# A change to a kernel

A Trainium2 kernel in raw Bass. Each change is traced through the code before it is run; then its result is given, and at the end why.

## The inputs

From the reference program:

~~~python
D_MODEL = 1024
BATCH = 1
SEQ = 512
DEPTH = 1
HEAD_DIM = 64
A_HEADS = D_MODEL // 128
B_HEADS = D_MODEL // 256
C_HEADS = D_MODEL // 256
A_DIM = A_HEADS * HEAD_DIM
B_DIM = B_HEADS * HEAD_DIM
C_DIM = C_HEADS * HEAD_DIM
D_MIX = A_DIM + B_DIM + C_DIM
IN_SPLITS = (A_DIM, A_DIM, A_DIM, A_HEADS, 2 * B_DIM, B_DIM, B_HEADS, B_HEADS, B_DIM, C_DIM, C_DIM, C_DIM, C_DIM)
IN_WIDTH = 3 * A_DIM + A_HEADS + 4 * B_DIM + 2 * B_HEADS + 4 * C_DIM
Q_BLOCK = 128
MLSTM_CHUNK = 64
HGRN_CHUNK = 16
MLSTM_CONV = 4
FFN_CONV = 3
D_FF = ((8 * D_MODEL // 3 + 255) // 256) * 256
EPS = 1e-6
ROPE_THETA = 10000.0
NORM_EPS = 1e-6
DIFF_HEADS = 4
DIFF_HEAD_DIM = 64
DIFF_V_DIM = 2 * DIFF_HEAD_DIM
DIFF_WIDTH = DIFF_HEADS * DIFF_V_DIM
DIFF_QK_COLS = DIFF_HEADS * 2 * DIFF_HEAD_DIM
MLA_HEADS = 4
MLA_NOPE = 128
MLA_ROPE = 64
MLA_V = 128
MLA_Q_RANK = 384
MLA_KV_RANK = 256
MLA_WIDTH = MLA_HEADS * MLA_V
IN_COLS = sum(SPLIT_SIZES)
_drawn_inputs = setup_inputs
def setup_inputs(seed=0):
    out = dict(first_inputs(seed))
    for name, value in second_inputs(seed + 1).items():
        if name != "x":
            out[name + "_2"] = value
    return out
def setup_inputs(seed=0):
    import zlib
    import numpy as np
    out = dict(_drawn_inputs(seed))
    spreads = {}
    factors = {'a_q_g': 5.184,
     'a_k_g': 5.099,
     'out_g': 4.174,
     'norm_ffn_g': 4.647,
     'ffn_conv_b': 4.396,
     'norm_in_2': 3.403,
     'diff_lambda_q1_2': 43.584,
     'diff_lambda_q2_2': 8.0,
     'diff_lambda_k2_2': 8.0,
     'diff_subln_2': 22.538,
     'mla_q_norm_2': 8.0,
     'mla_kv_norm_2': 8.0,
     'diff_lambda_k1_2': 8.0}
    for name, (base, spread) in spreads.items():
        noise = np.random.default_rng([zlib.crc32(name.encode()), seed]).standard_normal(out[name].shape)
        drawn = base * np.exp(spread * noise) if base else spread * noise
        out[name] = __import__('jax').numpy.asarray(drawn.astype(out[name].dtype))
    for name, factor in factors.items():
        out[name] = (out[name] * factor).astype(out[name].dtype)
    return out
~~~

## The kernel

This version passes the check below. Parts that the changes do not touch are left out, as marked.

~~~python
from contextlib import ExitStack
import numpy as np
import concourse.bass as bass
from concourse import mybir
F32 = mybir.dt.float32
F32R = mybir.dt.float32r
BF16 = mybir.dt.bfloat16
I32 = mybir.dt.int32
ACT = mybir.ActivationFunctionType
ALU = mybir.AluOpType
AX = mybir.AxisListType
P = 128
T = 512
NB = T // P
D = 1024
KD = D // P
HD = 64
AH, BH, CH = 8, 4, 4
LC = 16
NC = T // LC
DFF = 2816
FT = DFF // P
FHALF = (12, FT - 12)
HSLOT = 14
EPS = 1e-6
NEG = -1e30
LAMBDA_INIT = 0.2
MLA_SCALE = 192.0 ** -0.5
SLOT = 2048
KIB = 1024
OFF_AQ, OFF_AK, OFF_AV, OFF_AF, OFF_BQK, OFF_BV, OFF_BI, OFF_BF, OFF_BO, OFF_CQ, OFF_CF, OFF_CI, OFF_CG, _ = (
    int(v) for v in np.cumsum([0, 512, 512, 512, 8, 512, 256, 4, 4, 256, 256, 256, 256, 256]))
OFF_DQ, OFF_DK, OFF_DV, OFF_DG, OFF_CQ2, OFF_CKV, OFF_KR, OFF_MG, OFF_GD, OFF_GM, _ = (
    int(v) for v in np.cumsum([0, 512, 512, 512, 512, 384, 256, 64, 512, 1024, 1024]))
PCOL = {}
# ... lines 36 to 40 left out
NPC = sum(n for _, n in PCOL.values())
CCOL = {}
# ... lines 43 to 45 left out
NCC = sum(n for _, n in CCOL.values())
def constant_table():
    t = np.zeros((P, NCC), np.float32)
    r, c = np.arange(P)[:, None], np.arange(P)[None, :]
    def put(name, value):
        at, n = CCOL[name]
        t[:value.shape[0], at:at + n] = value
# ... lines 53 to 65 left out
    put("freq", np.tile(freq, 4)[:, None].astype(np.float32))
# ... lines 67 to 69 left out
def two_blocks(nc, x_d, w_in_d, b_in_d, w_gate_d, w_out_d, w_up_d, w_down_d, pos_d, w_in2_d, lam_d, w_uq_d, w_ukv_d,
               w_pd_d, w_pm_d, w_out2_d, g_mix_d, g_fin_d, par_d, con_d, out_d):
    ctx = ExitStack()
    with ctx:
        base = 1152
        def sb(name, shape, dt, kib):
            return nc.alloc_sbuf_tensor_at(name, shape, dt, offset=base + int(round(kib * KIB)))
        def sem(name):
            return ctx.enter_context(nc.semaphore(name))
# ... lines 79 to 98 left out
        ya_var, ya_rs, ya_n, ya_hi, ys_hi, y_lo = (sem(n) for n in ("ya_var", "ya_rs", "ya_n", "ya_hi", "ys_hi", "y_lo"))
# ... lines 100 to 116 left out
        tile_done = sem("tile_done")
# ... lines 118 to 121 left out
        hH = sb("act_hi", [P, KD, T], F32R, 64)
        hL = sb("act_lo", [P, KD, T], F32R, 80)
# ... lines 124 to 129 left out
        M = 104
# ... lines 131 to 135 left out
        U = sb("U", [P, HD, NC], F32, M)
# ... lines 137 to 164 left out
        PM = [sb(f"PM{i}", [P, 1280], F32, M + 5 * i) for i in range(2)]
# ... lines 166 to 174 left out
        xres = sb("xres", [P, NB, D], F32, M + 76.5)
# ... lines 176 to 225 left out
        ring = [ctx.enter_context(nc.psum_tensor(f"ring{i}", [P, T], F32)) for i in range(2)]
        bank = [ctx.enter_context(nc.psum_tensor(f"bank{i}", [P, T], F32)) for i in range(6)]
        def cc(name, r=slice(0, P)):
            at, n = CCOL[name]
            return con[r, at:at + n]
        def pc(name, i=0, n=1, r=slice(0, P)):
            return par[r, PCOL[name][0] + i:PCOL[name][0] + i + n]
        ident = cc("ident")
        sm_at = [0]
        def sm(n):
            at = sm_at[0]
            sm_at[0] += n
            assert sm_at[0] <= 300
            return small[:, at:at + n]
# ... lines 240 to 260 left out
        chunk_of = {}
        def chunk(name, *areas):
            parts, at = [], 0
            for sources in areas:
                if not isinstance(sources, list):
                    sources = [sources]
                nk, n = sources[0].shape[1], sum(src.shape[2] for src in sources)
                parts.append((at, nk, n, sources))
                at += nk * n
            assert at <= SLOT
            chunk_of[name] = len(chunks)
            chunks.append((name, parts, at))
        tiles = []
        tile_at = {}
        last_use = {}
        def tile(name, of=None):
            tile_at[name] = len(tiles)
            tiles.append(name)
            if of is not None:
                last_use[chunk_of[of]] = len(tiles) - 1
        k_in = w_in_d.rearrange("(k p) n -> p k n", p=P)
        k_out = w_out_d.rearrange("(k p) n -> p k n", p=P)
# ... lines 283 to 287 left out
        k_pd = w_pd_d.rearrange("(k p) n -> p k n", p=P)
        k_pm = w_pm_d.rearrange("(k p) n -> p k n", p=P)
        k_out2 = w_out2_d.rearrange("(k p) n -> p k n", p=P)
        order = []
        def stage(*s):
            order.append(s)
        POOL_GAIN = (1, 2)
        for s in (("x_norm", 0), ("x_norm", 1), ("x", 0), ("x_norm", 2), ("x_norm", 3), ("x", 1), ("x", 2), ("x", 3)):
            for half in range(2):
                if s[0] == "x":
                    stage(*s, half)
            if s[0] == "x_norm":
                stage(*s)
        stage("params")
        def in_chunk(name, at):
            chunk(name, k_in[:, :, at:at + 256])
        for i in range(2):
            chunk(f"c_f{i}", k_in[:, :, OFF_CF + P * i:OFF_CF + P * i + P])
        in_chunk("c_q", OFF_CQ)
        chunk("gates", w_gate_d)
        for i in range(2):
            in_chunk(f"b_qk{i}", OFF_BQK + 256 * i)
        in_chunk("c_g", OFF_CG)
        in_chunk("c_i", OFF_CI)
        in_chunk("b_o", OFF_BO)
        in_chunk("b_v", OFF_BV)
        for kind, at in (("a_q", OFF_AQ), ("a_k", OFF_AK), ("a_v", OFF_AV)):
            for i in range(2):
                in_chunk(f"{kind}{i}", at + 256 * i)
        def in_tile(kind, i, of):
            tile((kind, i), of)
            stage(kind, i)
        att = iter(range(LC - 1, -1, -1))
        in_tile("c_f", 0, "c_f0")
        in_tile("c_f", 1, "c_f1")
        in_tile("c_q", 0, "c_q")
        in_tile("c_q", 1, "c_q")
        stage("hg_begin")
        def attend(n):
            for _ in range(n):
                stage("hg_att", next(att))
        in_tile("gates", 0, "gates")
        attend(2)
        in_tile("b_qk", 0, "b_qk0")
        attend(3)
        in_tile("b_qk", 1, "b_qk0")
        attend(3)
        in_tile("b_qk", 2, "b_qk1")
        attend(3)
        in_tile("b_qk", 3, "b_qk1")
        attend(3)
        in_tile("c_g", 0, "c_g")
        attend(2)
        in_tile("c_g", 1, "c_g")
        stage("gate_math")
        stage("hg_att_out")
        stage("hg_kdT", 0)
        stage("hg_kdT", 1)
        in_tile("c_i", 0, "c_i")
        stage("gate_exp")
        def each(kind, p, parts):
            for i in parts:
                stage(kind, p, i)
# ... lines 351 to 366 left out
        stage("hg_y", 0)
        each("hg_u", 1, (0, 1))
        each("hg_vx", 1, (2, 3))
        stage("conv", 2)
        in_tile("b_v", 1, "b_v")
        each("hg_u", 1, (2, 3))
        each("hg_rep", 1, (0, 1))
        stage("hg_scan", 1)
        stage("conv", 3)
        stage("decay")
        in_tile("a_q", 0, "a_q0")
        stage("conv_act")
        stage("hg_o", 1)
        stage("hg_sq", 1)
        in_tile("a_q", 1, "a_q0")
        stage("hg_y", 1)
        stage("qk_sq", 0)
        rest = [("a_q", 2, "a_q1"), ("a_q", 3, "a_q1")] + [("a_k", i, f"a_k{i // 2}") for i in range(4)]
        rest += [("a_v", i, f"a_v{i // 2}") for i in (0, 2)]
        for i, (kind, t, of) in enumerate(rest):
            in_tile(kind, t, of)
            stage("qk_norm", i)
            if i + 1 < 8:
                stage("qk_sq", i + 1)
            if 1 <= i <= BH:
                stage("ml_o", i - 1)
            if i < BH:
                stage("ml", i)
            if i == BH + 1:
                stage("yb_norm")
        for half in range(2):
            chunk(f"wo_b{half}", k_out[:, 4:8, 512 * half:512 * half + 512])
        for half in range(2):
            chunk(f"wo_a{half}", k_out[:, 0:4, 512 * half:512 * half + 512])
        fox = [(qb, h) for qb in range(NB) for h in range(AH)]
        def attention(name, heads, norm, fill_at):
            n = NB * heads
            for u in range(n + 7):
                if u < n:
                    stage(name + "_s", u)
                if name == "dif" and 1 <= u < n + 1:
                    stage(name + "_c", u - 1)
                if 2 <= u < n + 2:
                    stage(name + "_t", u - 2)
                if 3 <= u < n + 3:
                    stage(name + "_v", u - 3)
                    if (u - 3) % heads == heads - 1:
                        stage(norm + "_n", (u - 3) // heads)
                if u >= 5 and (u - 5) % heads == heads - 1 and (u - 5) // heads < NB:
                    tile((norm, (u - 5) // heads))
                    stage(norm, (u - 5) // heads)
                for f in fill_at.get(u, []):
                    if f[0] in no_tile:
                        stage(*f)
                    elif len(f) == 3:
                        in_tile(*f)
                    else:
                        tile(f)
                        stage(*f)
        no_tile = ("y_split", "gate_act", "lat_t")
        def wo_b(*js):
            return [("wo_b", j, f"wo_b{j // 4}") for j in js]
        attention("fox", AH, "ya", {
            1: [("a_v", 1, "a_v0")], 4: [("a_v", 3, "a_v1")], 5: [("yb", 0), ("yb", 1)], 6: [("y_split", 0)], 7: [("y_split", 1)],
            8: [("y_split", 2)], 9: [("y_split", 3)], 10: wo_b(0), 13: wo_b(1), 17: wo_b(2), 21: wo_b(3), 26: wo_b(4), 34: wo_b(5, 6),
            37: wo_b(7)})
        for j in range(KD):
            tile(("wo_a", j), f"wo_a{j // 4}")
            stage("wo_a", j)
            stage("n_sq", 0, j)
            if j < KD // 2:
                stage("n_split", 0, j)
        stage("n_last", 0)
        for j in range(KD // 2, KD):
            stage("n_split", 0, j)
        def up_pair(c):
            for kind, at in (("gate", 0), ("up", DFF)):
                chunk(f"{kind}{c}", k_up[:, :, at + 256 * c:at + 256 * c + 256])
                for i in (2 * c, 2 * c + 1):
                    tile((kind, i), f"{kind}{c}")
                    stage(kind, i)
                    if (kind, i) == ("gate", 0):
                        stage("n_sum", 0)
        def down_half(half):
            k0, nk = half * FHALF[0], FHALF[half]
            for j in range(KD):
                chunk(f"down{half}{j}", k_down[:, k0:k0 + nk, P * j:P * j + P])
                tile(("down", half, j), f"down{half}{j}")
                stage("down", half, j)
                if (half, j) == (0, 2):
                    stage("rope_tables")
                if half == 1:
                    stage("n_sq", 1, j)
                    stage("n_split", 1, j)
                    if j == KD - 1:
                        stage("n_last", 1)
# ... lines 463 to 468 left out
        def in2_chunk(name, *areas):
            chunk(name, *[[k_in2[:, :, at:at + n] for at, n in area] for area in areas])
        for kind, at in (("dq", OFF_DQ), ("dk", OFF_DK), ("dv", OFF_DV)):
# ... lines 472 to 520 left out
        def upto(name):
            return tile_at[name] + 1
        def bank_free(name):
            return ring_free[tile_at[name] % 2]
        def drains(name):
            return tile_at[name] // 2 + 1
        def at_ring(name):
            return ring[tile_at[name] % 2]
        def v3(ap, b):
            return ap.rearrange("p (a b) -> p a b", b=b)
        def nslot(i, j):
            return (j + KD // 2) % KD if i == 0 else j
        def x_bank(b, half):
            return (ring + bank)[2 * b + half]
        def nrm_bank(n):
            return bank[4 if n >= 1 else 1]
        def score(b):
            return (bank[1][:, 0:T], bank[2][:, 0:T - P], bank[5][:, 0:T - 2 * P], bank[2][:, T - P:T])[b]
        HG = {("u", p, b): p * NB + b for p in range(2) for b in range(NB)}
        block = ctx.enter_context(nc.Block())
        @block.sync
        def _(sp):
# ... lines 543 to 548 left out
            for c, (name, parts, n) in enumerate(chunks):
                if name == "wo_b0":
                    sp.wait_ge(hg_done, 2)
                    sp.dma_start(xres[:], x_b).then_inc(xres_in, 16)
                if c >= 2:
                    sp.wait_ge(split_done, c - 1)
                for at, nk, w, sources in parts:
                    dst = raw[c % 2][:, at:at + nk * w].rearrange("p (k n) -> p k n", k=nk)
                    col = 0
                    for src in sources:
                        sp.dma_start(dst[:, :, col:col + src.shape[2]], src).then_inc(raw_in[c % 2], 16)
                        col += src.shape[2]
                if c == 1:
# ... lines 562 to 576 left out
        def _(pool):
# ... lines 578 to 582 left out
            for c, (name, parts, n) in enumerate(chunks):
                landed[c % 2] += 16 * sum(len(sources) for _, _, _, sources in parts)
                pool.wait_ge(raw_in[c % 2], landed[c % 2])
                if c >= 3:
                    pool.wait_ge(tile_done, last_use[c - 3] + 1)
                pool.tensor_scalar(whi[c % 3][:, 0:n], raw[c % 2][:, 0:n], 1.0, 0.0, ALU.mult, ALU.add).then_inc(hi_done, 1)
                pool.wait_ge(hi_done, c + 1)
                pool.tensor_tensor(wlo[c % 3][:, 0:n], raw[c % 2][:, 0:n], whi[c % 3][:, 0:n].bitcast(F32),
                                   ALU.subtract).then_inc(split_done, 1)
        @block.tensor
        def _(pe):
            def weights(of, part=0):
                c = chunk_of[of]
                at, nk, n, _ = chunks[c][1][part]
                pe.wait_ge(split_done, c + 1)
                return [w[c % 3][:, at:at + nk * n].rearrange("p (k n) -> p k n", k=nk) for w in (whi, wlo)]
            def product(out, pairs, last=True, before=None):
                for n, ((ah, al), (bh, bl)) in enumerate(pairs):
                    if before is not None:
                        before(n)
                    pe.matmul(out, ah, bh, start=(n == 0), stop=False)
                    pe.matmul(out, ah, bl, start=False, stop=False)
                    mm = pe.matmul(out, al, bh, start=False, stop=(last and n == len(pairs) - 1))
                return mm
            def open_bank(name):
                n = tile_at[name]
                if n >= 2:
                    pe.wait_ge(ring_free[n % 2], n // 2)
                return ring[n % 2]
            def channels(name, of, col, acts, nk=KD, part=0, before=None, turn=0):
                out = open_bank(name)
                wh, wl = weights(of, part)
                ah, al = acts
                pairs = [((wh[:, k, col:col + P], wl[:, k, col:col + P]), (ah[:, (k + turn) % KD, :], al[:, (k + turn) % KD, :]))
                         for k in range(nk)]
                product(out[:], pairs, before=before).then_inc(tile_done, 1)
            def tokens(name, of, i, acts):
                out = open_bank(name)
                wh, wl = weights(of)
                ah, al = acts
                for s in range(2):
                    b = 2 * i + s
                    pairs = [((ah[:, k, b * P:b * P + P], al[:, k, b * P:b * P + P]), (wh[:, k, :], wl[:, k, :])) for k in range(KD)]
                    mm = product(out[:, 256 * s:256 * s + 256], pairs)
                mm.then_inc(tile_done, 1)
            def keep_warm(n, out):
                for _ in range(n):
                    pe.matmul(out[:], zeros[:, 0:P], zeros[:], start=True, stop=True)
            pe.wait_ge(zeros_ready, 1)
            keep_warm(15, x_bank(NB - 1, 1))
            act = (hH, hL)
            for s in order:
                kind = s[0]
                if kind == "x":
                    b, half = s[1:]
                    pe.wait_ge(con_in, 16)
                    pe.wait_ge(x_h, b + 1)
                    out = x_bank(b, half)
                    for j in range(4):
                        mm = pe.transpose(out[:, j * P:j * P + P], htok[:, b, (4 * half + j) * P:(4 * half + j + 1) * P], ident)
                    mm.then_inc(x_mm, 1)
                    if half == 1 and b < NB - 1:
                        keep_warm((6, 4, 2)[b], x_bank(NB - 1, 1))
                    elif half == 1:
                        pe.wait_ge(h_lo, 1)
                        keep_warm(10, x_bank(0, 0))
                elif kind in ("c_f", "c_q", "c_g", "b_o", "gates"):
                    def split(k):
                        if k % (KD // 2) == 0:
                            pe.wait_ge(h_lo, 2 * NB - 1 + k // (KD // 2))
                    if kind == "c_f":
                        channels(s, f"c_f{s[1]}", 0, act, before=split if s[1] == 0 else None)
                    else:
                        channels(s, kind, P * s[1], act)
                elif kind in ("b_qk", "a_q", "a_k"):
                    channels((kind, s[1]), f"{kind}{s[1] // 2}", P * (s[1] % 2), act)
                elif kind in ("c_i", "b_v"):
                    tokens((kind, s[1]), kind, s[1], act)
                elif kind == "a_v":
                    tokens((kind, s[1]), f"a_v{s[1] // 2}", s[1] % 2, act)
                elif kind == "gate_cols":
                    pe.wait_ge(gate_rows, 2)
                    for n, src in enumerate((g1, g3)):
                        for b in range(NB):
                            mm = pe.transpose(bank[2][:, 16 * n + 4 * b:16 * n + 4 * b + 4], src[32:36, b * P:b * P + P],
                                              con[32:36, 32:36])
                    mm.then_inc(gate_cols, 1)
                elif kind == "hg_att":
                    j = s[1]
                    n = LC - 1 - j
                    pe.wait_ge(hg_a, n + 1)
                    first = 0 if n == 0 else j
                    row = CCOL["win"][0] + LC - 1 - j
                    for p in range(2):
                        mm = pe.matmul(v3(bank[p][0:64, :], LC)[:, :, first:], con[:, row:row + 64],
                                       v3(Ab[n % 2][:, p, :], LC)[:, :, first:], start=(n == 0), stop=(n == LC - 1))
                    mm.then_inc(hg_a_used, 1)
                elif kind == "hg_kdT":
                    p = s[1]
                    pe.wait_ge(hg_q, 1)
                    for b in range(NB):
                        mm = pe.transpose(bank[4 + p][:, b * P:b * P + P], kd[:, p, 8 * b:8 * b + 8, :], ident)
                    mm.then_inc(hg_kdT_mm, 1)
                elif kind == "hg_rep":
                    p, hh = s[1:]
                    n = 2 * p + hh
                    pe.wait_ge(hg_att_s, 2)
                    if n == 0:
                        pe.wait_ge(gate_cols_out, 1)
                    if n >= 2:
# ... lines 693 to 765 left out
                elif kind == "fox_s":
# ... lines 767 to 779 left out
                    out = bank[u % 2]
                    pe.matmul(out[:, 0:n], qT[r, h // 2, qb * P:qb * P + P], kT[r, h // 2, 0:n], start=True, stop=False)
                    pe.matmul(out[:, 0:n], selb[:, h:h + 1].broadcast_to([P, P]), negB[:, 0:n], start=False, stop=False)
                    pe.matmul(out[:, qb * P:n], identb[:], maskb[:], start=False, stop=True).then_inc(fox_s_mm, 1)
                elif kind == "fox_t":
                    u = s[1]
                    qb, h = fox[u]
                    pe.wait_ge(fox_e, u + 1)
                    if u >= 2:
                        pe.wait_ge(fox_pt, u - 1)
                    for b in range(qb + 1):
                        mm = pe.transpose(bank[2 + u % 2][:, b * P:b * P + P], Pf[u % 2][:, b * P:b * P + P], ident)
                    mm.then_inc(fox_t_mm, 1)
                elif kind == "fox_v":
                    u = s[1]
                    qb, h = fox[u]
                    pe.wait_ge(fox_pt, u + 1)
                    if u == 0:
                        pe.wait_ge(nrm_rs, 10)
                    if qb % 2 == 0 and h % 4 == 0:
                        of = ("a_v", 2 * (h // 4) + qb // 2)
                        pe.wait_ge(bank_free(of), drains(of))
                    if h == 0:
                        if qb >= 2:
                            pe.wait_ge(fox_o_free, qb - 1)
                    for b in range(qb + 1):
                        mm = pe.matmul(bank[4 + qb % 2][:, HD * h:HD * h + HD], PTs[u % 2][:, b * P:b * P + P],
                                       av[:, b, HD * h:HD * h + HD], start=(b == 0), stop=(b == qb))
                    mm.then_inc(fox_v_mm, 1)
                elif kind == "ya":
                    qb = s[1]
                    out = open_bank(("ya", qb))
                    pe.wait_ge(ya_n, qb + 1)
                    for j in range(4):
                        mm = pe.transpose(out[:, j * P:j * P + P], on[:, 2 * j:2 * j + 2, :], ident)
                    mm.then_inc(tile_done, 1)
                elif kind == "wo_b":
                    j = s[1]
                    if j == 0:
                        pe.wait_ge(y_lo, 4)
                        pe.wait_ge(xres_in, 16)
                    out = open_bank(s)
                    wh, wl = weights(f"wo_b{j // 4}")
                    col = P * (j % 4)
                    product(out[:], [((wh[:, k, col:col + P], wl[:, k, col:col + P]), (hH[:, 4 + k, :], hL[:, 4 + k, :])) for k in range(4)],
                            last=False)
                    for b in range(NB):
                        mm = pe.matmul(out[:, b * P:b * P + P], xres[:, b, j * P:j * P + P], ident, start=False, stop=(b == NB - 1))
                    mm.then_inc(tile_done, 1)
                elif kind == "wo_a":
                    j = s[1]
                    if j == 0:
                        pe.wait_ge(y_lo, 4 + NB)
                    channels(s, f"wo_a{j // 4}", P * (j % 4), act, nk=4)
                elif kind == "n_sum":
                    i = s[1]
                    pe.wait_ge(n_acc, (KD - 1) * (i + 1))
                    if i == 0:
                        pe.wait_ge(fox_e, len(fox))
                    pe.matmul(bank[0][:], cc("ones"), sacc[:], start=True, stop=True).then_inc(n_mm, 1)
                elif kind == "rs_col":
                    pe.wait_ge(n_rs, 2)
                    for b in range(NB):
                        mm = pe.matmul(bank[5][:, b:b + 1], rsn[:, b * P:b * P + P], con[:, 0:1], start=True, stop=True)
                    mm.then_inc(col_mm, 1)
                elif kind in ("gate", "up"):
                    def first(k):
                        pe.wait_ge(n_lo, k + 1)
                    channels(s, f"{kind}{s[1] // 2}", P * (s[1] % 2), act, before=first if s == ("gate", 0) else None, turn=KD // 2)
                elif kind == "down":
                    half, j = s[1:]
                    k0, nk = half * FHALF[0], FHALF[half]
                    def first(k):
                        pe.wait_ge(hid_lo, k0 + k + 1)
                    out = open_bank(s)
                    wh, wl = weights(f"down{half}{j}")
                    product(out[:], [((wh[:, k, :], wl[:, k, :]), (hidH[:, (k0 + k) % HSLOT, :], hidL[:, (k0 + k) % HSLOT, :]))
                                     for k in range(nk)], before=first if j == 0 else None).then_inc(tile_done, 1)
                elif kind in ("dq", "dk", "dg", "mg", "gd", "gm"):
                    def first(k):
                        pe.wait_ge(n_lo, KD + k + 1)
                    channels(s, f"{kind}{s[1] // 2}", P * (s[1] % 2), act, before=first if s == ("dq", 0) else None)
                elif kind == "dv":
                    tokens(s, f"dv{s[1] // 2}", s[1] % 2, act)
                elif kind == "lat":
                    i = s[1]
                    channels(s, ("cq0", "cq0", "cq1", "ckv", "ckv")[i], (0, P, 0, 0, P)[i], act)
                elif kind == "kr":
                    channels(s, "cq1", 0, act, part=1)
                elif kind == "lat_norm":
                    which = ((0, 1, 2), (3, 4))[s[1]]
                    out = open_bank(s)
                    pe.wait_ge(lat_sq, which[-1] + 1)
                    for n in which:
                        mm = pe.matmul(out[:], cc("ones"), latS[n][:], start=(n == which[0]), stop=(n == which[-1]))
                    mm.then_inc(tile_done, 1)
                elif kind in ("qn", "qr", "kn"):
# ... lines 877 to 889 left out
                    first = 3 if kind == "kn" else 0
                    product(out[:], [(w, (latH[first + k][:], latL[first + k][:])) for k, w in enumerate(st)]).then_inc(tile_done, 1)
                elif kind == "mv":
                    b = s[1]
# ... lines 894 to 899 left out
                elif kind == "dif_s":
# ... lines 901 to 906 left out
                    for m in range(2):
# ... lines 908 to 910 left out
                        pe.matmul(bank[m][:, 0:n], dq[r, h, qb * P:qb * P + P], dk[r, h, 0:n], start=True, stop=False)
                        pe.matmul(bank[m][:, qb * P:n], identb[:], maskb[:], start=False, stop=True).then_inc(dif_s_mm, 1)
                elif kind == "dif_t":
                    u = s[1]
# ... lines 915 to 944 left out
                elif kind == "mla_s":
# ... lines 946 to 957 left out
                    pe.matmul(out[:, 0:n], qr[r, h // 2, qb * P:qb * P + P], kr[r, 0:n], start=False, stop=False)
                    pe.matmul(out[:, qb * P:n], identb[:], maskb[:], start=False, stop=True).then_inc(mla_s_mm, 1)
                elif kind == "mla_t":
                    u = s[1]
# ... lines 962 to 978 left out
                    def first(k):
                        pe.wait_ge(m_lo, k + 1)
# ... lines 981 to 990 left out
        def _(act):
            steps = [0]
            def step():
                steps[0] += 1
                return steps[0]
            loaded = ["natural_log_exp_and_others"]
            act.preload_act_table_set(loaded[0])
            def A(out, src, func, **more):
                home = {ACT.Exp: "natural_log_exp_and_others", ACT.Ln: "natural_log_exp_and_others", ACT.Silu: "silu_and_others",
                        ACT.Sin: "silu_and_others", ACT.Sigmoid: "sigmoid_and_others"}.get(func)
                if home is not None and home != loaded[0]:
                    loaded[0] = home
                    act.preload_act_table_set(home)
                return act.activation(out, src, func, **more)
            for s in order:
# ... lines 1006 to 1015 left out
                elif kind == "x":
                    b, half = s[1:]
                    act.wait_ge(x_mm, 2 * b + half + 1)
                    A(hH[:, 4 * half:4 * half + 4, b * P:b * P + P], v3(x_bank(b, half)[:], P), ACT.Identity).then_inc(h_hi, 1)
                elif kind == "params":
                    act.wait_ge(par_in, 16)
                    act.wait_ge(lb_d, 1)
                    A(lbe, lbd, ACT.Exp).then_inc(lb_e, 1)
                elif kind == "c_f":
# ... lines 1025 to 1027 left out
                    A(cf[:, p].rearrange("p c t -> p (c t)"), at_ring(s)[:], ACT.Sigmoid, bias=pc("b_cf", p))
                    A(ck[:, p].rearrange("p c t -> p (c t)"), at_ring(s)[:], ACT.Sigmoid, bias=nbcf[:, p:p + 1], scale=-1.0).then_inc(bank_free(s), 1)
                elif kind == "c_q":
                    p = s[1]
                    act.wait_ge(tile_done, upto(s))
                    A(cq[:, p, :, 0:LC], v3(at_ring(s)[:], LC), ACT.Silu, bias=pc("b_cq", p)).then_inc(bank_free(s), 1)
                elif kind == "c_g":
                    act.wait_ge(tile_done, upto(s))
                    A(cg[:, s[1], :], at_ring(s)[:], ACT.Silu, bias=pc("b_cg", s[1])).then_inc(bank_free(s), 1)
                elif kind == "b_o":
                    act.wait_ge(tile_done, upto(s))
                    A(bo[:, s[1], :], at_ring(s)[:], ACT.Sigmoid, bias=pc("b_bo", s[1])).then_inc(bank_free(s), 1)
                elif kind == "gates":
                    act.wait_ge(tile_done, upto(s))
                    A(gz[:], at_ring(s)[0:96, :], ACT.Identity, bias=pc("b_gate", r=slice(0, 96))).then_inc(bank_free(s), 1)
                elif kind == "gate_math":
                    act.wait_ge(bank_free(("gates", 0)), drains(("gates", 0)))
# ... lines 1045 to 1052 left out
                elif kind in ("b_qk", "a_q", "a_k"):
                    i = s[1]
                    dst, b = {"b_qk": (bqk[:, i, 3:T + 3], "b_bqk"), "a_q": (qT[:, i, :], "b_aq"), "a_k": (kT[:, i, :], "b_ak")}[kind]
                    act.wait_ge(tile_done, upto(s))
                    A(dst, at_ring(s)[:], ACT.Identity, bias=pc(b, i)).then_inc(bank_free(s), 1)
                elif kind == "hg_att_out":
                    act.wait_ge(hg_a_used, LC)
# ... lines 1060 to 1073 left out
                elif kind in ("hg_sq", "qk_sq"):
# ... lines 1075 to 1081 left out
                    else:
                        src = (qT if i < 4 else kT)[:, i % 4, :]
                        of = ("a_q" if i < 4 else "a_k", i % 4)
                        act.wait_ge(bank_free(of), drains(of))
                    A(scr[n % 2][:], src, ACT.Square).then_inc(nrm_sq, 1)
                elif kind in ("hg_y", "qk_norm"):
# ... lines 1088 to 1119 left out
                elif kind == "ya":
                    qb = s[1]
                    act.wait_ge(bank_free(s), drains(s))
                    A(hH[:, 0:4, qb * P:qb * P + P], yt[:], ACT.Identity).then_inc(ya_hi, 1)
                elif kind == "y_split":
                    i = s[1]
                    src = (bo if i < 2 else cg)[:, i % 2, :]
                    if i == 0:
                        act.wait_ge(bank_free(("yb", 0)), drains(("yb", 0)))
                        act.wait_ge(bank_free(("yb", 1)), drains(("yb", 1)))
                        act.wait_ge(hg_done, 2)
                        act.wait_ge(tile_done, upto(("a_v", 3)))
                    A(hH[:, 4 + i, :], src, ACT.Identity).then_inc(ys_hi, 1)
                elif kind == "wo_b":
                    j = s[1]
                    act.wait_ge(tile_done, upto(s))
                    A(xT[:, j, :], at_ring(s)[:], ACT.Identity).then_inc(bank_free(s), 1)
                elif kind == "n_sq":
                    i, j = s[1:]
# ... lines 1139 to 1144 left out
                elif kind == "n_split":
                    i, j = s[1:]
                    if i == 0 and j == KD // 2:
                        act.wait_ge(tile_done, upto(("wo_a", KD - 1)))
                    A(hH[:, nslot(i, j), :], xT[:, j, :], ACT.Identity, scale=pc(("g_ffn", "g_in2")[i], j)).then_inc(n_hi, 1)
                elif kind == "n_sum":
                    i = s[1]
# ... lines 1152 to 1233 left out
                elif kind == "lat_norm":
# ... lines 1235 to 1238 left out
                    else:
                        act.wait_ge(lat_t, 3)
                    A(rsl[:], at_ring(s)[:], ACT.Ln, bias=cc("eps"), scale=1.0 / (384, 256)[i]).then_inc(bank_free(s), 1)
                    act.wait_ge(bank_free(s), drains(s))
                    A(rsl[:], rsl[:], ACT.Exp, scale=-0.5).then_inc(lat_rs, 1)
# ... lines 1244 to 1248 left out
                elif kind in ("qn", "kn"):
                    act.wait_ge(tile_done, upto(s))
                    A((qn if kind == "qn" else kn)[:, s[1], :], at_ring(s)[:], ACT.Identity, scale=MLA_SCALE if kind == "qn" else 1.0).then_inc(bank_free(s), 1)
                elif kind == "mv":
                    act.wait_ge(tile_done, upto(s))
                    A(mv[:, s[1], :], at_ring(s)[:], ACT.Identity).then_inc(bank_free(s), 1)
                elif kind == "mla_s":
                    u = s[1]
# ... lines 1257 to 1263 left out
                elif kind in ("gd_act", "gm_act"):
                    i = s[1]
                    of = (kind[:2], i)
                    act.wait_ge(bank_free(of), drains(of))
                    gate = (sgd if kind == "gd_act" else sgm)[i % 2][:]
                    A(gate, gate, ACT.Sigmoid).then_inc(gd_on if kind == "gd_act" else gm_on, 1)
# ... lines 1270 to 1280 left out
                elif kind == "out":
                    c, i = s[1:]
                    act.wait_ge(tile_done, upto(s))
                    A(xo[:, 2 * i:2 * i + 2, 256 * c:256 * c + 256], v3(at_ring(s)[:], 256), ACT.Identity).then_inc(bank_free(s), 1)
                    act.wait_ge(bank_free(s), drains(s))
                    for e in range(2):
# ... lines 1287 to 1302 left out
        def _(dve):
            steps = [0]
            def step():
                steps[0] += 1
                return steps[0]
            TT, TS, STT, CP = dve.tensor_tensor, dve.tensor_scalar, dve.scalar_tensor_tensor, dve.tensor_copy
            def wide(ap, n):
                return ap.unsqueeze(2).broadcast_to([ap.shape[0], ap.shape[1], n])
            def low(hi, full, dst):
                return TT(dst, full, hi.bitcast(F32), ALU.subtract)
            dve.memset(zeros[:], 0.0).then_inc(zeros_ready, 1)
            for s in order:
# ... lines 1315 to 1324 left out
                elif kind == "x":
                    b, half = s[1:]
                    k = slice(4 * half, 4 * half + 4)
                    dve.wait_ge(h_hi, 2 * b + half + 1)
                    low(hH[:, k, b * P:b * P + P], v3(x_bank(b, half)[:], P), hL[:, k, b * P:b * P + P]).then_inc(h_lo, 1)
                elif kind == "params":
                    dve.wait_ge(par_in, 16)
# ... lines 1332 to 1337 left out
                    dve.wait_ge(dve_step, step())
                    CP(identb[:], cc("ident")).then_inc(mask_ready, 1)
                    CP(maskb[:], cc("neg")).then_inc(mask_ready, 1)
                    CP(selb[:], cc("sel")).then_inc(mask_ready, 1)
# ... lines 1342 to 1404 left out
                elif kind == "decay":
# ... lines 1406 to 1409 left out
                    for part in range(3):
                        CP(negT[:], negC[:]).then_inc(dve_step, 1)
                        dve.wait_ge(dve_step, step())
                        CP(negB[32 * part:32 * part + 8, :], negT[:]).then_inc(negC_ready, 1)
                        dve.wait_ge(negC_ready, part + 1)
                        if part < 2:
                            TT(negC[:], negC[:], negT[:], ALU.subtract).then_inc(dve_step, 1)
# ... lines 1417 to 1453 left out
                elif kind == "hg_vx":
# ... lines 1455 to 1458 left out
                    of = ("c_i", b // 2)
                    dve.wait_ge(bank_free(of), drains(of))
                    if n == 0:
                        dve.wait_ge(hg_a_used, LC)
# ... lines 1463 to 1554 left out
                elif kind == "yb":
                    p = s[1]
                    dve.wait_ge(tile_done, upto(s))
                    STT(bo[:, p, :], at_ring(s)[:], pc("g_out", 4 + p), bo[:, p, :], ALU.mult, ALU.mult).then_inc(bank_free(s), 1)
                elif kind == "fox_s":
                    u = s[1]
# ... lines 1561 to 1588 left out
                elif kind == "ya":
                    qb = s[1]
                    dve.wait_ge(tile_done, upto(s))
                    if qb >= 1:
                        dve.wait_ge(ya_hi, qb)
                    TT(yt[:], v3(at_ring(s)[:], P), wide(pc("g_out", 0, 4), P), ALU.mult).then_inc(bank_free(s), 1)
                    dve.wait_ge(ya_hi, qb + 1)
                    t = slice(qb * P, qb * P + P)
                    low(hH[:, 0:4, t], yt[:], hL[:, 0:4, t]).then_inc(y_lo, 1)
                    dve.wait_ge(y_lo, 4 + qb + 1)
                elif kind == "y_split":
                    i = s[1]
                    dve.wait_ge(ys_hi, i + 1)
                    low(hH[:, 4 + i, :], (bo if i < 2 else cg)[:, i % 2, :], hL[:, 4 + i, :]).then_inc(y_lo, 1)
                elif kind == "wo_a":
                    j = s[1]
                    dve.wait_ge(tile_done, upto(s))
                    dve.wait_ge(bank_free(("wo_b", j)), drains(("wo_b", j)))
                    TT(xT[:, j, :], xT[:, j, :], at_ring(s)[:], ALU.add).then_inc(bank_free(s), 1)
                elif kind in ("n_sq", "n_last"):
                    i = s[1]
# ... lines 1610 to 1622 left out
                elif kind in ("gate", "up"):
# ... lines 1624 to 1634 left out
                    if i >= 2:
                        dve.wait_ge(conv_g if kind == "gate" else conv_u, i - 1)
                        dve.wait_ge(hidden, i - 1)
                    TT(z[:, 2:T + 2], at_ring(s)[:], rsn[:], ALU.mult).then_inc(bank_free(s), 1)
                    dve.wait_ge(bank_free(s), drains(s))
                    TS(dst[:], z[:, 0:T], pc("w_fconv", g + i), pc("b_fconv", g + i), ALU.mult, ALU.add).then_inc(dve_step, 1)
# ... lines 1641 to 1657 left out
                elif kind == "down":
                    half, j = s[1:]
                    dve.wait_ge(tile_done, upto(s))
                    if half == 1:
                        dve.wait_ge(bank_free(("down", 0, j)), drains(("down", 0, j)))
                    TT(xT[:, j, :], xT[:, j, :], at_ring(s)[:], ALU.add).then_inc(bank_free(s), 1)
                elif kind == "rope_tables":
                    dve.wait_ge(pos_in, 16)
# ... lines 1666 to 1673 left out
                    for which in range(2):
# ... lines 1675 to 1687 left out
                        for part in parts:
                            STT(dst[:], turn[:], -part, src[:], ALU.mult, ALU.add).then_inc(dve_step, 1)
                            dve.wait_ge(dve_step, step())
                            src = dst
# ... lines 1692 to 1711 left out
                elif kind in ("dq", "dk", "qr", "kr"):
# ... lines 1713 to 1722 left out
                    dve.wait_ge(rope_z, n + 1)
                    STT(dst, at_ring(s)[:], sc, c[:], ALU.mult, ALU.mult).then_inc(bank_free(s), 1)
                    STT(zs[n % 2][:], zs[n % 2][:], sc, sn[:], ALU.mult, ALU.mult).then_inc(dve_step, 1)
                    dve.wait_ge(dve_step, step())
# ... lines 1727 to 1740 left out
                elif kind in ("dg", "mg", "lat"):
                    i = s[1]
                    dst = lat[i][:] if kind == "lat" else (sdg if kind == "dg" else smg)[:, i, :]
                    dve.wait_ge(tile_done, upto(s))
                    TT(dst, at_ring(s)[:], rsn[:], ALU.mult).then_inc(bank_free(s), 1)
                elif kind in ("gd", "gm"):
                    i = s[1]
                    dve.wait_ge(tile_done, upto(s))
                    if i >= 2:
                        dve.wait_ge(gated_d if kind == "gd" else gated_m, i - 1)
                    TT((sgd if kind == "gd" else sgm)[i % 2][:], at_ring(s)[:], rsn[:], ALU.mult).then_inc(bank_free(s), 1)
                elif kind == "dif_s":
                    u = s[1]
# ... lines 1754 to 1801 left out
                elif kind in ("yd", "ym"):
# ... lines 1803 to 1808 left out
                    if kind == "yd":
                        STT(yt2[:], v3(at_ring(s)[:], P), gsub, gate[:, :, t], ALU.mult, ALU.mult).then_inc(bank_free(s), 1)
                    else:
                        TT(yt2[:], v3(at_ring(s)[:], P), gate[:, :, t], ALU.mult).then_inc(bank_free(s), 1)
                    n = qb + (0 if kind == "yd" else NB)
                    dve.wait_ge(o_hi, n + 1)
# ... lines 1815 to 1825 left out
                elif kind in ("pd", "pm"):
# ... lines 1827 to 1834 left out
                    elif i >= 2:
                        if i >= 2:
                            dve.wait_ge(merged, i - 1)
                    TT(dst[:], at_ring(s)[:], src[:], ALU.mult).then_inc((gated_d if kind == "pd" else gated_m), 1)
                    dve.wait_ge((gated_d if kind == "pd" else gated_m), i + 1)
                    if kind == "pd":
# ... lines 1841 to 1869 left out
def kernel(**inputs):
# ... lines 1871 to 1877 left out
    def cols(name, v):
        at, n = PCOL[name]
        par[:, at:at + n] = v.reshape(n, P).T
# ... lines 1881 to 1907 left out
    for name, v in send:
        v = _np.ascontiguousarray(v)
        arrays[f"in_{name}"] = v
        args.append(nc.dram_tensor(f"in_{name}", v.shape, _mybir.dt.from_np(v.dtype), kind="ExternalInput").ap())
    args.append(nc.dram_tensor("out_0", (T, D), F32, kind="ExternalOutput").ap())
# ... lines 1913 to 1916 left out
~~~

## The check

Each version is built for the chip and then run in the instruction-level simulator with its race detector on. The run must end, and the outputs must be finite and agree with the reference within bounds. A version can fail by a data race, a semaphore race, a deadlock, NaN or inf, wrong values, a read of memory that it has not written, or a refusal by the build. The simulator fills memory that was never written with NaN and refuses most reads of bytes that still belong to an earlier tile.

## Change 1, to the kernel above

~~~diff
--- before.py
+++ after.py
@@ -315,7 +315,10 @@
             for i in range(2):
                 in_chunk(f"{kind}{i}", at + 256 * i)
         def in_tile(kind, i, of):
-            tile((kind, i), of)
+            if (kind, i) in tile_at:
+                last_use[chunk_of[of]] = tile_at[kind, i]
+            else:
+                tile((kind, i), of)
             stage(kind, i)
         att = iter(range(LC - 1, -1, -1))
         in_tile("c_f", 0, "c_f0")
@@ -394,6 +397,10 @@
                 stage("ml", i)
             if i == BH + 1:
                 stage("yb_norm")
+        def begin(kind, i, part):
+            if part == 0:
+                tile((kind, i))
+            stage("begin", kind, i, part)
         for half in range(2):
             chunk(f"wo_b{half}", k_out[:, 4:8, 512 * half:512 * half + 512])
         for half in range(2):
@@ -418,6 +425,8 @@
                 for f in fill_at.get(u, []):
                     if f[0] in no_tile:
                         stage(*f)
+                    elif len(f) == 3 and isinstance(f[2], int):
+                        begin(*f)
                     elif len(f) == 3:
                         in_tile(*f)
                     else:
@@ -427,9 +436,11 @@
         def wo_b(*js):
             return [("wo_b", j, f"wo_b{j // 4}") for j in js]
         attention("fox", AH, "ya", {
-            1: [("a_v", 1, "a_v0")], 4: [("a_v", 3, "a_v1")], 5: [("yb", 0), ("yb", 1)], 6: [("y_split", 0)], 7: [("y_split", 1)],
-            8: [("y_split", 2)], 9: [("y_split", 3)], 10: wo_b(0), 13: wo_b(1), 17: wo_b(2), 21: wo_b(3), 26: wo_b(4), 34: wo_b(5, 6),
-            37: wo_b(7)})
+            0: [("a_v", 1, 0), ("yb", 0), ("yb", 1)], 1: [("a_v", 1, "a_v0")], 2: [("a_v", 3, 0)], 3: [("a_v", 3, "a_v1")],
+            4: [("y_split", 0), ("y_split", 1)], 5: [("y_split", 2), ("y_split", 3)],
+            6: [("wo_b", 0, 0)], 7: [("wo_b", 0, 1)], 8: wo_b(0), 9: [("wo_b", 1, 0)], 10: [("wo_b", 1, 1)], 11: wo_b(1),
+            12: [("wo_b", 2, 0)], 13: [("wo_b", 2, 1)], 14: wo_b(2), 15: [("wo_b", 3, 0)], 16: [("wo_b", 3, 1)], 17: wo_b(3),
+            21: [("wo_b", 4, 0)], 22: [("wo_b", 4, 1)], 23: wo_b(4), 34: [("wo_b", 5, 0), ("wo_b", 5, 1), *wo_b(5), ("wo_b", 6, 0), ("wo_b", 6, 1), *wo_b(6)], 37: [("wo_b", 7, 0), ("wo_b", 7, 1), *wo_b(7)]})
         for j in range(KD):
             tile(("wo_a", j), f"wo_a{j // 4}")
             stage("wo_a", j)
@@ -616,15 +627,16 @@
                 pairs = [((wh[:, k, col:col + P], wl[:, k, col:col + P]), (ah[:, (k + turn) % KD, :], al[:, (k + turn) % KD, :]))
                          for k in range(nk)]
                 product(out[:], pairs, before=before).then_inc(tile_done, 1)
-            def tokens(name, of, i, acts):
-                out = open_bank(name)
+            def tokens(name, of, i, acts, begun=0, until=2):
+                out = ring[tile_at[name] % 2] if begun else open_bank(name)
                 wh, wl = weights(of)
                 ah, al = acts
-                for s in range(2):
+                for s in range(begun, until):
                     b = 2 * i + s
                     pairs = [((ah[:, k, b * P:b * P + P], al[:, k, b * P:b * P + P]), (wh[:, k, :], wl[:, k, :])) for k in range(KD)]
                     mm = product(out[:, 256 * s:256 * s + 256], pairs)
-                mm.then_inc(tile_done, 1)
+                if until == 2:
+                    mm.then_inc(tile_done, 1)
             def keep_warm(n, out):
                 for _ in range(n):
                     pe.matmul(out[:], zeros[:, 0:P], zeros[:], start=True, stop=True)
@@ -659,7 +671,7 @@
                 elif kind in ("c_i", "b_v"):
                     tokens((kind, s[1]), kind, s[1], act)
                 elif kind == "a_v":
-                    tokens((kind, s[1]), f"a_v{s[1] // 2}", s[1] % 2, act)
+                    tokens((kind, s[1]), f"a_v{s[1] // 2}", s[1] % 2, act, begun=s[1] % 2)
                 elif kind == "gate_cols":
                     pe.wait_ge(gate_rows, 2)
                     for n, src in enumerate((g1, g3)):
@@ -813,18 +825,25 @@
                     for j in range(4):
                         mm = pe.transpose(out[:, j * P:j * P + P], on[:, 2 * j:2 * j + 2, :], ident)
                     mm.then_inc(tile_done, 1)
+                elif kind == "begin" and s[1] == "a_v":
+                    tokens(s[1:3], f"a_v{s[2] // 2}", s[2] % 2, act, until=1)
+                elif kind == "begin":
+                    _, name, j, part = s
+                    out = at_ring((name, j)) if part else open_bank((name, j))
+                    if j == 0:
+                        pe.wait_ge(y_lo, 2 * part + 2)
+                    wh, wl = weights(f"wo_b{j // 4}")
+                    col = P * (j % 4)
+                    for k in (2 * part, 2 * part + 1):
+                        pe.matmul(out[:], wh[:, k, col:col + P], hH[:, 4 + k, :], start=(k == 0), stop=False)
+                        pe.matmul(out[:], wh[:, k, col:col + P], hL[:, 4 + k, :], start=False, stop=False)
+                        pe.matmul(out[:], wl[:, k, col:col + P], hH[:, 4 + k, :], start=False, stop=False)
                 elif kind == "wo_b":
                     j = s[1]
                     if j == 0:
-                        pe.wait_ge(y_lo, 4)
                         pe.wait_ge(xres_in, 16)
-                    out = open_bank(s)
-                    wh, wl = weights(f"wo_b{j // 4}")
-                    col = P * (j % 4)
-                    product(out[:], [((wh[:, k, col:col + P], wl[:, k, col:col + P]), (hH[:, 4 + k, :], hL[:, 4 + k, :])) for k in range(4)],
-                            last=False)
                     for b in range(NB):
-                        mm = pe.matmul(out[:, b * P:b * P + P], xres[:, b, j * P:j * P + P], ident, start=False, stop=(b == NB - 1))
+                        mm = pe.matmul(at_ring(s)[:, b * P:b * P + P], xres[:, b, j * P:j * P + P], ident, start=False, stop=(b == NB - 1))
                     mm.then_inc(tile_done, 1)
                 elif kind == "wo_a":
                     j = s[1]
~~~

### Trace

**Step 1. The diff in order.**
- `in_tile`: if the tile already has a number, only `last_use` is set; the stage is still issued.
- `begin(kind, i, part)`: part 0 takes a tile number, and every part issues a `begin` stage.
- Fill dispatch: a 3-tuple with an int in third place goes to `begin`.
- Fill table: the first half of a_v 1, a_v 3, yb, y_split and wo_b 0 to 4 move earlier; a_v 1, a_v 3 and wo_b are split.
- `tokens`: gains `begun`/`until`; touches a ring bank and `tile_done`.
- PE `a_v`: for a_v 1 and a_v 3, only the second 256 columns at the `a_v` stage.
- PE `begin`: first half of a_v, or two k-slices of wo_b; waits on `y_lo`, `split_done`, `ring_free`.
- PE `wo_b`: only the xres transposes remain, ending in `tile_done`.

**Step 2. Numbers and names.** `begin("a_v", 1, 0)` calls `tile(("a_v", 1))` with no `of`. Chunk a_v0 already has a `last_use` from a_v 0. At u=1 `in_tile("a_v", 1, "a_v0")` finds the key and sets `last_use` to that number. Is there a window where the chunk could be freed too early? `last_use` is read only when the pool block is emitted, after all stages have been laid out, so the final value applies. The same holds for wo_b0, with j=3 last, and wo_b1, with j=7 last. Closed.

**Step 3. Dispatch.** `("a_v", 1, "a_v0")` has a string third, so it goes to `in_tile`. `("wo_b", 0, 1)` has an int and goes to `begin`, where part 1 takes no new tile. `("yb", 0)` has length 2, so it takes a tile and a stage. The unpacked `*wo_b(5)` yields one 3-tuple with a string. All are legal tuples.

**Step 4. Halves of one bank.** For a_v 1, b=2 writes columns 0..255 and b=3 writes 256..511. The second half's `start=True` clears the written bits of the whole bank, not its data, as the Trainium skill's PSUM page states. The first half has already finished its sum, so nothing is lost. For wo_b, only `k == 0` in part 0 starts. Parts 0 and 1 plus the four xres matmuls use `start=False`, with the same products in the same order. This needs no other write in that bank between the parts. The next steps check that.

**Step 5. Ring order at u=0.** Let n be the number of a_v 1. At u=0 the fills are `[("a_v", 1, 0), ("yb", 0), ("yb", 1)]`, so a_v 1 = n, yb 0 = n+1 and yb 1 = n+2. The ring bank is chosen by `ring[tile_at[name] % 2]`, so yb 1 has the same bank as a_v 1. The second half of a_v 1 comes only at u=1, behind `fox_s` 1. Does yb 1 therefore open a bank whose tile is half done?

PE queue order is: begin a_v 1 (columns 0..255, no increment because `until` is 1), yb 0, yb 1, `fox_s` 1, then a_v 1 (columns 256..511, `tile_done`).

The usual opener is `pe.wait_ge(ring_free[n % 2], n // 2)`. For n+2 it wants (n+2)//2 = n//2 + 1, which is exactly `drains(("a_v", 1))`. That value is reached only after a_v 1 has been drained. The PE branch for yb is left out; every visible tile user opens its bank this way (`channels`, `tokens`, `ya`, `begin`, `lat_norm`, `down`).

**Step 6. Can a_v 1 be drained early?** `tile_done` counts completions without names. Before u=0 it reaches n. Begin a_v 1 adds nothing. yb 0 raises it to n+1, which is `upto(("a_v", 1))`. So the a_v 1 drain's wait could be met by the wrong increment, if its engine gets there.

The a_v drain lines are left out. ACT's `y_split` carries an explicit `act.wait_ge(tile_done, upto(("a_v", 3)))`, which would be needless had ACT drained a_v 3 just before. That points to DVE as the drainer.

On DVE, stages run in the same `order`: yb 0, yb 1, then a_v 1. The yb 0 branch is printed: `dve.wait_ge(tile_done, upto(s))`, with upto = n+2. PE has given only n+1, and the next increment is yb 1's, which sits behind the `ring_free` wait of step 5.

**Step 7. The cycle.**
- PE at yb 1 waits for `ring_free[n % 2]` >= n//2 + 1.
- That increment comes from DVE's a_v 1 stage, behind DVE's yb 0.
- DVE yb 0 waits for `tile_done` >= n+2.
- The missing increment comes from PE's yb 1 or later.

Neither can move. ACT soon stops too, since `fox_s` 1 on PE is behind yb 1. No timing changes this, because both queues are in program order.

**Step 8. If the left-out lines differ.** Were ACT the drainer, it might pass on yb 0's increment and read a bank whose second half was not computed: a wait met by another tile's increment. Were yb 1 not to wait for its bank, it would overwrite columns of a_v 1. Neither reading gives a correct run.

**Step 9. Remaining moves.** a_v 3: begun at u=2, finished at u=3, with no tile between. wo_b 0: u=6, 7, 8. wo_b 1: 9, 10, 11. ya 0 takes its tile at u=12 ahead of begin wo_b 2, and wo_b 2 ends at 14. wo_b 3: 15 to 17. ya 1 falls at 20, before wo_b 4 at 21 to 23. ya 2 falls at 28. wo_b 5 and 6 at 34 are each complete before the next opens. ya 3 is at 36 and wo_b 7 at 37. None of these has another tile inside its window; only a_v 1 has.

**Step 10. y_lo.** Part 0 of wo_b 0 waits for 2 and part 1 for 4, matching k = 0,1 and k = 2,3 of hH[4+k]. The y_split stages are at u=4 and 5, before u=6, and `y_split` 0 waits for a_v 3 to finish, so PE's reads of the old activations are over. Each low part follows its high part through `ys_hi`. `xres_in` is still waited for before the transposes. Closed.

**Step 11. Weighing.** The rest of the split is sound. The two yb tiles between the halves of a_v 1 break the two-bank ring and the unnamed `tile_done` count. The first consequence expected is PE stuck opening yb 1 while DVE is stuck at yb 0, on every schedule.

Verdict before the run: it deadlocks (chance of passing: 3 in 100).

### Result

The version deadlocked.

~~~text
DeadlockException: Deadlock detected!
simulate(): machine quiescent with 19 timeline(s) still parked — deadlock:
  core 0 I-2226: parked on SemWait { wait: SyncWait { sync_type: semaphore, id: 248, ant_name: Some("ring_free1"), wait_mode: sem_ge_imm, wait_value: Some(14), wait_reg: None }, receive_overhead_ns: 12 }
  core 0 I-256: parked on SemWait { wait: SyncWait { sync_type: semaphore, id: 110, ant_name: Some("split_done"), wait_mode: sem_ge_imm, wait_value: Some(19), wait_reg: None }, receive_overhead_ns: 0 }
  core 0 I-515: parked on SemWait { wait: SyncWait { sync_type: semaphore, id: 246, ant_name: Some("tile_done"), wait_mode: sem_ge_imm, wait_value: Some(31), wait_reg: None }, receive_overhead_ns: 35 }
  core 0 I-7427: parked on SemWait { wait: SyncWait { sync_type: semaphore, id: 167, ant_name: Some("fox_m"), wait_mode: sem_ge_imm, wait_value: Some(2), wait_reg: None }, receive_overhead_ns: 8 }
  core 0 I-8733: parked on SemWait { wait: SyncWait { sync_type: semaphore, id: 246, ant_name: Some("tile_done"), wait_mode: sem_ge_imm, wait_value: Some(29), wait_reg: None }, receive_overhead_ns: 7 }
[cut]
~~~

## Trying a fix

Step 7 found it. With n = 27, PE waits for `ring_free1` 14 at yb 1 and DVE for `tile_done` 29 at yb 0. Yb 0 also counts as `last_use` of a_v0. Both yb tiles must follow a_v 1's second half. The message is cut.

~~~diff
--- before.py
+++ after.py
@@ -437,5 +437,5 @@
             return [("wo_b", j, f"wo_b{j // 4}") for j in js]
         attention("fox", AH, "ya", {
-            0: [("a_v", 1, 0), ("yb", 0), ("yb", 1)], 1: [("a_v", 1, "a_v0")], 2: [("a_v", 3, 0)], 3: [("a_v", 3, "a_v1")],
+            0: [("a_v", 1, 0)], 1: [("a_v", 1, "a_v0"), ("yb", 0), ("yb", 1)], 2: [("a_v", 3, 0)], 3: [("a_v", 3, "a_v1")],
             4: [("y_split", 0), ("y_split", 1)], 5: [("y_split", 2), ("y_split", 3)],
             6: [("wo_b", 0, 0)], 7: [("wo_b", 0, 1)], 8: wo_b(0), 9: [("wo_b", 1, 0)], 10: [("wo_b", 1, 1)], 11: wo_b(1),
~~~

Tile numbers stay as they were, but `tile_done` now rises for a_v 1 before yb 0, so its drain frees the bank that yb 1 needs, and a_v0 is released only after its last read. Yb still precedes a_v 3 and `y_split` 0. The remaining risk is a fault that the deadlock hid: wo_b and `y_split` run earlier than before, and `xT` or another buffer may overlap data still live behind left-out waits. Chance of passing: 82 in 100.

The patched version passed the check.

The pass bears out that the yb tiles between the halves of a_v 1 were the fault. It moved both at once, so that a single tile there would also be wrong follows from the code and not from the run. No buffer fault showed behind the deadlock; the patched version was not run on a chip. It cures the fault without extra waits and keeps every split, giving up only the yb stages at u=0. "Both yb tiles must follow a_v 1's second half" is too strong: standing before its first half also leaves the window empty. No other printed window holds a foreign tile.

## Why change 1 failed

The rule comes from the code: with two ring banks, tile n+2 cannot open until tile n is drained, and here the stage that drains tile n stands behind `yb` 0 and `fox_s` 1. DVE is held at `yb` 0 and ACT by `fox_m`, each for work that PE has queued behind its opening of tile n+2, so the two tiles between the halves close a cycle. One would avoid this cycle, but its `tile_done` increment reaches the count that both the drain and the pool's `last_use` wait want. Before the change, a_v 1 was finished in one stage. The waits are real semaphore waits, so a chip would hang too (not run).

The trace in hindsight. The verdict was right; steps 5 to 7 decided it. Step 7's "That increment comes from DVE's a_v 1 stage" rests on left-out lines, and the result does not settle which engine drains a_v 1. Either way the bank stays unreleased in this run, so step 8's guess that ACT "might pass on yb 0's increment" is not borne out. Step 5's reading that yb 1 waits for its bank is confirmed. Step 2 wrongly closes the question of `last_use` by its final value alone; that value is a count, which yb 0's increment meets while the second half of a_v 1 still has to read chunk a_v0. The message agrees: the wait for `tile_done` 31 is the pool's wait on chunk a_v1, which comes after it has passed the wait on a_v0 and written wo_b1 into the same buffers. The try's "Yb 0 also counts as `last_use` of a_v0" means this increment; the recorded `last_use` is a_v 1's own number. Steps 9 and 10 are consistent with the patched version, which changes only where the yb tiles stand.

To carry over. When a tile's work is split into stages over a two-bank ring, number the tiles opened between its first and last part. If one has the same parity, its bank wait needs a drain whose stage comes later in the order, and the run deadlocks where the draining engine is held before that stage by work that lies behind the bank wait. Any one at all that is also finished there completes an unnamed count early.
